# A change to a kernel

A Trainium2 kernel in raw Bass. Each change is traced through the code before it is run; then its result is given, and at the end why.

## The inputs

From the reference program:

~~~python
D_MODEL = 1024
BATCH = 1
SEQ = 512
DEPTH = 2
DEC_BATCH = 1
DEC_SEQ = 32
PAST_LEN = 256
CHUNK = 64
N_MIXERS = 2
N_A_LAYERS = (DEPTH + 1) // 2
N_B_LAYERS = DEPTH // 2
A_HEADS = 16
A_KV_HEADS = 4
A_GROUP = A_HEADS // A_KV_HEADS
A_HEAD_DIM = 64
WINDOW = 128
WIN_CHUNKS = WINDOW // CHUNK
B_HEADS = 8
B_HEAD_DIM = 64
B_Q_BLOCK = 128
N_GROUPS = 4
EXPERTS_PER_GROUP = 8
TOP_K_IN_GROUP = 2
D_EXPERT = 256
NORM_EPS = 1e-6
SUBLN_EPS = 1e-5
kernel_name = "hybrid_swa_sink_diffattn_hmoe_stream_step"
_drawn_inputs = setup_inputs
def setup_inputs(seed: int = 0) -> dict:
    key = jax.random.key(seed)
    ks = iter(jax.random.split(key, 32))
    f32 = jnp.float32
    def nrm(shape, scale):
        return jax.random.normal(next(ks), shape, f32) * scale
    a_w = (A_HEADS + 2 * A_KV_HEADS) * A_HEAD_DIM
    b_w = B_HEADS * 2 * B_HEAD_DIM
    a_len = min(WINDOW, PAST_LEN)
    G, E, F, D = N_GROUPS, EXPERTS_PER_GROUP, D_EXPERT, D_MODEL
    return {
        "x_prompt": nrm((BATCH, SEQ, D), 1.0),
        "x_sample": nrm((DEC_BATCH, DEC_SEQ, D), 1.0),
        "cache_a_k": nrm((N_A_LAYERS, DEC_BATCH, a_len, A_KV_HEADS, A_HEAD_DIM), 1.0),
        "cache_a_v": nrm((N_A_LAYERS, DEC_BATCH, a_len, A_KV_HEADS, A_HEAD_DIM), 1.0),
        "cache_b_k": nrm((N_B_LAYERS, DEC_BATCH, PAST_LEN, B_HEADS, 2 * B_HEAD_DIM), 1.0),
        "cache_b_v": nrm((N_B_LAYERS, DEC_BATCH, PAST_LEN, B_HEADS, 2 * B_HEAD_DIM), 1.0),
        "norm_mix": 1.0 + nrm((DEPTH, D), 0.01),
        "norm_ffn": 1.0 + nrm((DEPTH, D), 0.01),
        "norm_final": 1.0 + nrm((D,), 0.01),
        "w_a_qkv": nrm((N_A_LAYERS, D, a_w), D ** -0.5),
        "b_a_qkv": nrm((N_A_LAYERS, a_w), 0.02),
        "a_sinks": nrm((N_A_LAYERS, A_HEADS), 0.5),
        "w_a_o": nrm((N_A_LAYERS, A_HEADS * A_HEAD_DIM, D), (A_HEADS * A_HEAD_DIM) ** -0.5),
        "w_b_qkv": nrm((N_B_LAYERS, D, 3 * b_w), D ** -0.5),
        "b_lambda": nrm((N_B_LAYERS, 4, B_HEAD_DIM), 0.1),
        "b_subln": 1.0 + nrm((N_B_LAYERS, 2 * B_HEAD_DIM), 0.01),
        "w_b_o": nrm((N_B_LAYERS, b_w, D), b_w ** -0.5),
        "w_route_group": nrm((DEPTH, D, G), D ** -0.5),
        "b_route_group": nrm((DEPTH, G), 0.01),
        "w_route_expert": nrm((DEPTH, D, G * E), D ** -0.5),
        "b_route_expert": nrm((DEPTH, G * E), 0.01),
        "w_gate": nrm((DEPTH, G, E, D, F), D ** -0.5),
        "w_up": nrm((DEPTH, G, E, D, F), D ** -0.5),
        "w_down": nrm((DEPTH, G, E, F, D), F ** -0.5),
    }
def setup_inputs(seed=0):
    import zlib
    import numpy as np
    out = dict(_drawn_inputs(seed))
    spreads = {}
    factors = {'norm_final': 5.968, 'b_subln': 3.491, 'b_route_group': 3.032}
    for name, (base, spread) in spreads.items():
        noise = np.random.default_rng([zlib.crc32(name.encode()), seed]).standard_normal(out[name].shape)
        drawn = base * np.exp(spread * noise) if base else spread * noise
        out[name] = __import__('jax').numpy.asarray(drawn.astype(out[name].dtype))
    for name, factor in factors.items():
        out[name] = (out[name] * factor).astype(out[name].dtype)
    return out
~~~

## The kernel

This version passes the check below. Parts that the changes do not touch are left out, as marked.

~~~python
from contextlib import ExitStack
import numpy as np
import concourse.bass as bass
from concourse import mybir
F32 = mybir.dt.float32
I32 = mybir.dt.int32
U32 = mybir.dt.uint32
ALU = mybir.AluOpType
ACT = mybir.ActivationFunctionType
AX = mybir.AxisListType.X
D = 1024
SEQ, DEC, PAST = 512, 32, 256
CHUNK, WINDOW = 64, 128
N = SEQ + DEC
P = 128
KD = D // P
NT = 5
ROWS = [P, P, P, P, DEC]
COL = [P * t for t in range(NT)]
HALF_N = N // 2
A_HEADS, A_KV, HD = 16, 4, 64
A_GROUP = A_HEADS // A_KV
AQ, AKV = A_HEADS * HD, A_KV * HD
B_HEADS, BHD = 8, 128
SCALE = HD ** -0.5
LAM_INIT = 0.8 - 0.6 * float(np.exp(-0.3))
EPS, SUB_EPS = 1e-6, 1e-5
MASKED = 1e32
BIG = 1e30
G, EPG, F = 4, 8, 256
NE = G * EPG
CAP = 64
MAX_EXTRA = 17
KEY0 = 2048
OUT_HALF = D // 2
RING, SLOT = 6, 2048
A_STREAM0, A_SLOTS = 0, (AQ + 2 * AKV) // F + D // F
B_SLOTS = 3 * D // F + D // F
MOE_STREAM0 = [A_SLOTS, A_SLOTS + 3 * NE + B_SLOTS]
B_STREAM0 = A_SLOTS + 3 * NE
C_ID, C_REV, C_K1, C_K2, C_HALF, C_THR, C_IOTA, C_END = 0, 128, 160, 165, 170, 171, 179, 211
def a_slopes():
    return [float(np.float32(2.0 ** (-8.0 * (h + 1) / A_HEADS))) for h in range(A_HEADS)]
def b_slopes():
    return [float(np.float32(2.0 ** (-8.0 * (h + 1) / B_HEADS))) for h in range(B_HEADS)]
# ... lines 46 to 58 left out
    seen = (ka // CHUNK >= q // CHUNK) & (ka // CHUNK <= q // CHUNK + WINDOW // CHUNK)
# ... lines 60 to 62 left out
    seen = (kb - 3 * P) // CHUNK <= q // CHUNK
# ... lines 64 to 66 left out
    def __init__(self, sem):
        self.sem, self.n = sem, 0
    def __call__(self, eng, instruction):
        self.n += 1
        instruction.then_inc(self.sem, 1)
        eng.wait_ge(self.sem, self.n)
def build(nc, I, O):
    ctx = ExitStack()
    with ctx:
        program(nc, ctx, I, O)
def program(nc, ctx, I, O):
    def sb(name, shape, dt=F32):
        return ctx.enter_context(nc.sbuf_tensor(name, shape, dt))
    def sem(name):
        return ctx.enter_context(nc.semaphore(name))
    hn_dram = nc.dram_tensor("hn_scratch", [N, D], F32).ap()
    y2_dram = nc.dram_tensor("y2_scratch", [4 * N, OUT_HALF], F32).ap()
    ring = sb("ring", [P, RING, SLOT])
# ... lines 85 to 91 left out
    AREA = 29696
    area = sb("area", [P, AREA])
    def part(at, *shape):
        n = int(np.prod(shape))
        v = area[:, at:at + n]
        if len(shape) == 2:
            v = v.rearrange("p (a b) -> p a b", b=shape[1])
        if len(shape) == 3:
            v = v.rearrange("p (a b c) -> p a b c", b=shape[1], c=shape[2])
        return v
    qT = part(0, KD, N)
    R_K = KD * N
    kTa = part(R_K, A_KV, SEQ + WINDOW + DEC)
    kTb = part(R_K, B_HEADS, SEQ + PAST + DEC)
    R_V = R_K + B_HEADS * (SEQ + PAST + DEC)
    va = part(R_V, 6, AKV)
    vb = part(R_V, 7, D)
    R_TAB = R_V + 7 * D
    tabA = part(R_TAB, A_HEADS, 2 * P)
    tabB = part(R_TAB, B_HEADS, 4 * P)
    R_W = R_TAB + 4096
    dist_a = part(R_W, 2 * P)
    dist_b = part(R_W + 5120, 4 * P)
    kst = part(R_W + 512, 6, A_KV * 2 * HD)
    kca = part(R_W + 512 + 3072, AKV)
    kbt = part(R_W, NT, D)
    kcb = part(R_V, 2, D)
    E_A = [part(R_W + 1024 * i, 4, 2 * P) for i in range(3)]
    PT_A = [part(R_W + 3072 + 1024 * i, 4, 2, P) for i in range(2)]
    E_B = [part(R_W + 2048 * i, 4, 4 * P) for i in range(3)]
    PT_B = part(R_W + 6144, 2, 4, P)
    ON = [part(R_W + 7168 + 256 * i, 2, P) for i in range(2)]
    gbc = part(R_W, D)
    ynorm = [part(R_W + D * (1 + i), D) for i in range(2)]
    junk = part(R_W + 3 * D, D)
    xg = [part(1024 * i, D) for i in range(2)]
    xts = [part(2048 + 512 * i, KD, CAP) for i in range(2)]
    sil = [part(3072 + 256 * i, F) for i in range(2)]
    hmul = [part(3584 + 256 * i, F) for i in range(2)]
    hts = [part(4096 + 128 * i, 2, CAP) for i in range(2)]
    yout = [part(4352 + 512 * i, OUT_HALF) for i in range(2)]
    y2b = [part(5376 + 2048 * i, 2, D) for i in range(2)]
    ovw = part(9472, 3, SLOT)
    M0 = 15616
    rT = part(M0, N)
    lg = part(M0 + 544, NT, 36)
    keytab = part(M0 + 736, N)
# ... lines 139 to 142 left out
    gw = part(M0 + 2560, 2, 8)
    keytmp = part(M0 + 2576, N)
    ovs = part(M0 + 3120, 128)
    assert M0 + 3248 <= R_W
    idx_i = sb("idx_i", [P, 3, NE], I32)
    cur_i = sb("cur_i", [P, 8], I32)
    ov_i = sb("ov_i", [P, 8], I32)
    ov_u = sb("ov_u", [1, 8], U32)
    ss, rstd, pbase = small[:, 0:8], small[:, 8:16], small[:, 16:24]
# ... lines 152 to 160 left out
    lamb = bkv[:, 128:384].rearrange("p (a b) -> p a b", b=HD)
    ps = ctx.enter_context(nc.psum_tensor("ps", [P, 8, 512], F32))
    w_ready = [sem(f"w_ready{i}") for i in range(RING)]
    const_in = sem("const_in")
    passed = sem("passed")
    x_in = [sem(f"x_in{i}") for i in range(2)]
    bias_in = sem("bias_in")
# ... lines 168 to 176 left out
    k_out, v_out = sem("k_out"), sem("v_out")
    pool_own, dve_own, act_own = sem("pool_own"), sem("dve_own"), sem("act_own")
    q_mm, q_act, q_dve = sem("q_mm"), sem("q_act"), sem("q_dve")
    kv_mm, kv_sb, k_flip, k_sb = sem("kv_mm"), sem("kv_sb"), sem("k_flip"), sem("k_sb")
    cachek_sb = sem("cachek_sb")
    tab_ready = sem("tab_ready")
    at = {}
    for layer in "ab":
# ... lines 185 to 188 left out
    ptd = {c: sem(f"{c}_pt_dve") for c in "ab"}
# ... lines 190 to 195 left out
    ones = cst[:, C_REV + NE - 1:C_REV + NE]
    zeroed, ix_cur = sem("zeroed"), sem("ix_cur")
    ix_s = sem("ix_s")
    gath = [sem(f"gath{i}") for i in range(2)]
    scat = [sem(f"scat{i}") for i in range(2)]
    x_flip, x_sb, gu_mm, silu, h_sb, h_flip, ht_sb, d_mm, ye_sb = (
        sem("x_flip"), sem("x_sb"), sem("gu_mm"), sem("silu"), sem("h_sb"), sem("h_flip"), sem("ht_sb"),
        sem("d_mm"), sem("ye_sb"))
    ov = [{k: sem(f"ov{k}{l}") for k in ("count", "own", "pick", "mask", "list", "idx", "w", "gath", "xf", "xs", "gu",
                                         "silu", "h", "hf", "ht", "d", "y", "scat", "irow")} for l in range(2)]
    y2_in = [sem(f"y2_in{i}") for i in range(2)]
    def wait_apart(eng, s, value):
        eng.wait_ge(s, value)
        eng.sem_inc(passed, 1)
    def slot(n):
        return n % RING
    def landed(n):
        return 16 * (n // RING + 1)
    def slot_left(n):
        layer, i = (0, n) if n < A_SLOTS else (1, n - B_STREAM0)
        if i < 4:
            return q_mm, 8 * layer + 2 * i + 2
        n_kv = (2, 8)[layer]
        if i < 4 + n_kv:
            return kv_mm, 2 * NT * layer + NT * (i - 3)
        return o_mm, 4 * NT * layer + 4 * (NT - 1) + i - 3 - n_kv
    def a_unit(u):
        t, j = divmod(u, A_KV)
        if t == 0:
            return t, j, 0, P, P, [(0, P)]
        if t < 4:
            return t, j, (t - 1) * P, 2 * P, 0, [(t - 1, P), (t, P)]
        return t, j, SEQ, WINDOW + DEC, 0, [(4, P), (5, DEC)]
    def b_unit(u):
        t, hp = divmod(u, B_HEADS // 2)
        if t < 4:
            return t, hp, 0, P * (t + 1), (3 - t) * P, [(i, P) for i in range(t + 1)]
        return t, hp, SEQ, PAST + DEC, P, [(4, P), (5, P), (6, DEC)]
    UNITS = NT * 4
    def blk(kb, total):
        return min(P, total - kb * P)
    block = ctx.enter_context(nc.Block())
    @block.sync
    def _(sp):
        def load(n, src):
            sp.dma_start(ring[:, slot(n), :].rearrange("p (k f) -> p k f", f=src.shape[-1]), src) \
              .then_inc(w_ready[slot(n)], 16)
        def rows8(w, lo, hi):
            return w[:, lo:hi].rearrange("(p k) f -> p k f", k=KD)
        def rows128(w, lo, hi):
            return w[:, lo:hi].rearrange("(k p) f -> p k f", p=P)
# ... lines 247 to 250 left out
        gate = [I["w_gate"][l].rearrange("g e (p k) f -> (g e) p k f", k=KD) for l in range(2)]
        up = [I["w_up"][l].rearrange("g e (p k) f -> (g e) p k f", k=KD) for l in range(2)]
        down = [I["w_down"][l].rearrange("g e (c p) d -> (g e) p c d", p=P) for l in range(2)]
        def expert_loads(layer, e, n):
            own = NE * layer
            for j, w in enumerate((gate, up, down)):
                if isinstance(e, int):
                    sp.wait_ge(*slot_left(n + j - RING))
                elif j < 2:
                    sp.wait_ge(gu_mm, own + e - 1)
                else:
                    sp.wait_ge(d_mm, own + e - 1)
                src = w[layer][e] if isinstance(e, int) else w[layer][bass.ds(e, 1)].rearrange("o p k f -> p (o k) f")
                s = slot(n + j)
                sp.dma_start(ring[:, s, :].rearrange("p (k f) -> p k f", f=src.shape[-1]), src) \
                  .then_inc(w_ready[s], 16)
        def moe_loads(layer):
            base = MOE_STREAM0[layer]
            for e in range(2):
                expert_loads(layer, e, base + 3 * e)
            with sp.Fori(1, NE // 2) as i:
                for u in range(2):
                    expert_loads(layer, 2 * i + u, base + 3 * u)
            s = ov[layer]
            sp.wait_ge(s["count"], 1)
            extra = sp.value_load(ov_i[0:1, layer:layer + 1], min_val=0, max_val=MAX_EXTRA)
            with sp.If(extra > 0):
                with sp.Fori(0, extra) as o:
                    wait_apart(sp, s["pick"], o + 1)
                    e = sp.value_load(ov_u[0:1, 0:1], min_val=0, max_val=NE - 1)
                    for j, w in enumerate((gate, up, down)):
                        src = w[layer][bass.ds(e, 1)].rearrange("o p k f -> p (o k) f")
                        sp.dma_start(ovw[:, j, :].rearrange("p (k f) -> p k f", f=src.shape[-1]), src) \
                          .then_inc(s["w"], 16)
        for n in range(A_SLOTS):
            if n >= RING:
                sp.wait_ge(*slot_left(n - RING))
            load(n, a_src[n])
        moe_loads(0)
        for i in range(B_SLOTS):
            n = B_STREAM0 + i
            if i < RING:
                sp.wait_ge(d_mm if i % 3 == 2 else gu_mm, NE - 1 + i // 3)
            else:
                sp.wait_ge(*slot_left(n - RING))
            load(n, b_src[i])
        moe_loads(1)
    @block.gpsimd
    def _(pool):
        own = Link(pool_own)
        def bcast(dst, src, s):
            pool.dma_start(dst, src).then_inc(s, 16)
        def norm_small(n, rows=None):
            for t in range(NT):
                r = ROWS[t]
                pool.wait_ge(sumsq, NT * n + t + 1)
                own(pool, nc.gpsimd.tensor_scalar(pbase[:r, t:t + 1], ss[:r, t:t + 1], 1.0 / D, EPS, ALU.mult, ALU.add))
                nc.gpsimd.tensor_tensor(rstd[:r, t:t + 1], pbase[:r, t:t + 1], neghalf[:r, 0:1], ALU.pow) \
                    .then_inc(rstd_ready, 1)
                if rows and t > 0:
                    rows(t - 1)
            if rows:
                rows(NT - 1)
        def rows_out(n):
            def rows(t):
                r = ROWS[t]
                pool.wait_ge(y_ready, NT * n + t + 1)
                if n == 4:
                    dst = O[0][0, COL[t]:COL[t] + P, :] if t < 4 else O[1][0]
                else:
                    dst = hn_dram[COL[t]:COL[t] + r, :]
                pool.dma_start(dst, ynorm[t % 2][:r, :]).then_inc(y_out[t % 2], 16)
            norm_small(n, rows)
        def g_load(w, after=None):
            if after is not None:
                pool.wait_ge(*after)
            pool.dma_start(gbc, w.rearrange("(o d) -> o d", o=1).broadcast_to([P, D])).then_inc(g_in, 16)
        pool.dma_start(cst[:, :], I["const"]).then_inc(const_in, 16)
        g_load(I["norm_mix"][0])
# ... lines 330 to 342 left out
        for l in range(2):
            pool.dma_start(stage_g[:, l], I["w_route_group"][l].rearrange("(p k) g -> p k g", k=KD)).then_inc(router_in, 16)
            pool.dma_start(stage_e[:, l], I["w_route_expert"][l].rearrange("(p k) g -> p k g", k=KD)).then_inc(router_in, 16)
            pool.dma_start(brT[0:G, l:l + 1], I["b_route_group"][l].rearrange("(g o) -> g o", o=1),
                           allow_slow_non_contiguous=True).then_inc(router_in, 16)
            pool.dma_start(brT[G:G + NE, l:l + 1], I["b_route_expert"][l].rearrange("(g o) -> g o", o=1),
                           allow_slow_non_contiguous=True).then_inc(router_in, 16)
        pool.wait_ge(cache_a_in, 48)
        for h, slope in enumerate(a_slopes()):
# ... lines 352 to 376 left out
        def moe(layer):
            n = 1 + 2 * layer
            c0 = "ab"[layer]
            g_load(I["norm_ffn"][layer], (at[c0, "o"], UNITS))
            rows_out(n)
            for b in range(2):
                ins = nc.gpsimd.memset(xg[b], 0.0)
            own(pool, ins)
            for b in range(2):
                pool.wait_ge(y_out[b], 16 * (3, 2)[b] * (layer + 1))
            pool.wait_ge(r_idx, layer + 1)
            def pick(e, b):
                nc.gpsimd.tensor_copy(cur_i[:, 4 * b + 1:4 * b + 2], idx_i[:, 1, bass.ds(e, 1)]).then_inc(ix_cur, 1)
            def gather(e, b):
                wait_apart(pool, ix_cur, NE * layer + e + 1)
                nc.gpsimd.indirect_dma_start(xg[b][0:CAP, :], None, hn_dram,
                                             bass.IndirectOffsetOnAxis(ap=cur_i[0:CAP, 4 * b + 1:4 * b + 2], axis=0),
                                             bounds_check=N - 1, oob_is_err=False).then_inc(gath[b], 16)
            def copy_scatter_index(e, b):
                nc.gpsimd.tensor_copy(cur_i[:, 4 * b + 2:4 * b + 3], idx_i[:, 0, bass.ds(e, 1)]).then_inc(ix_s, 1)
            def scatter(e, b):
                pool.wait_ge(ye_sb, NE * layer + e + 1)
                wait_apart(pool, ix_s, NE * layer + e + 1)
                nc.gpsimd.indirect_dma_start(y2_dram,
                                             bass.IndirectOffsetOnAxis(ap=cur_i[:, 4 * b + 2:4 * b + 3], axis=0),
                                             yout[b], None, bounds_check=4 * N - 1, oob_is_err=False) \
                    .then_inc(scat[b], 16)
            for e in range(2):
                pick(e, e)
                gather(e, e)
            for e in range(2):
                copy_scatter_index(e, e)
                pool.wait_ge(x_flip, NE * layer + e + 1)
                pick(e + 2, e)
                gather(e + 2, e)
                scatter(e, e)
            with pool.Fori(1, NE // 2 - 1) as i:
                for b in range(2):
                    e = 2 * i + b
                    pool.wait_ge(scat[b], (NE // 2 * layer + i) * 16)
                    copy_scatter_index(e, b)
                    pool.wait_ge(x_flip, NE * layer + e + 1)
                    pick(e + 2, b)
                    gather(e + 2, b)
                    scatter(e, b)
            for b in range(2):
                e = NE - 2 + b
                pool.wait_ge(scat[b], (NE // 2 * layer + NE // 2 - 1) * 16)
                copy_scatter_index(e, b)
                scatter(e, b)
            s = ov[layer]
            for b in range(2):
                pool.wait_ge(scat[b], NE // 2 * (layer + 1) * 16)
            pool.wait_ge(s["count"], 1)
            extra = pool.value_load(ov_i[0:1, layer:layer + 1], min_val=0, max_val=MAX_EXTRA)
            with pool.If(extra > 0):
                with pool.Fori(0, extra) as o:
                    wait_apart(pool, s["idx"], o + 1)
                    nc.gpsimd.indirect_dma_start(xg[0][0:CAP, :], None, hn_dram,
                                                 bass.IndirectOffsetOnAxis(ap=ov_i[0:CAP, 4:5], axis=0),
                                                 bounds_check=N - 1, oob_is_err=False).then_inc(s["gath"], 16)
                    wait_apart(pool, s["y"], o + 1)
                    nc.gpsimd.indirect_dma_start(y2_dram,
                                                 bass.IndirectOffsetOnAxis(ap=ov_i[:, 5:6], axis=0),
                                                 yout[0], None, bounds_check=4 * N - 1, oob_is_err=False) \
                        .then_inc(s["scat"], 16)
        moe(0)
        g_load(I["norm_mix"][1], (hid_moe[0], NT))
# ... lines 445 to 447 left out
        for i in range(2):
            pool.dma_start(kcb[:, i, :], I["cache_b_k"][0, 0, P * i:P * i + P].rearrange("s h d -> s (h d)")) \
                .then_inc(cache_b_in, 16)
            pool.dma_start(vb[:, 4 + i, :], I["cache_b_v"][0, 0, P * i:P * i + P].rearrange("s h d -> s (h d)")) \
                .then_inc(cache_b_in, 16)
        pool.dma_start(dist_b, I["dist_b"]).then_inc(dist_b_in, 16)
        norm_small(2)
        pool.wait_ge(dist_b_in, 16)
# ... lines 456 to 459 left out
        for t in range(NT):
            dst = O[6][0, 0, COL[t]:COL[t] + P] if t < 4 else O[8][0, 0]
            pool.dma_start(dst.rearrange("s h d -> s (h d)"), kbt[:ROWS[t], t, :]).then_inc(k_out, 16)
        pool.wait_ge(kv_sb, 2 * NT + 8 * NT)
        for t in range(NT):
            dst = O[7][0, 0, COL[t]:COL[t] + P] if t < 4 else O[9][0, 0]
            pool.dma_start(dst.rearrange("s h d -> s (h d)"), vb[:ROWS[t], t if t < 4 else 6, :]).then_inc(v_out, 16)
        def rms(u):
            t = b_unit(u)[0]
            r = ROWS[t]
            pool.wait_ge(at["b", "sq"], u + 1)
            sm = st[u % 3]
            own(pool, nc.gpsimd.tensor_scalar(sm[:r, 22:24], sm[:r, 20:22], 1.0 / BHD, SUB_EPS, ALU.mult, ALU.add))
            nc.gpsimd.tensor_tensor(sm[:r, 24:26], sm[:r, 22:24], neghalf[:r, 0:2], ALU.pow).then_inc(at["b", "rms"], 1)
# ... lines 474 to 493 left out
        own = Link(act_own)
# ... lines 495 to 514 left out
        def xt_copy(n, t):
            r = ROWS[t]
            b = 2 * (t % 2)
            act.wait_ge(y_flip, NT * n + t + 1)
            nc.scalar.activation(xT[:, 0:4, COL[t]:COL[t] + r],
                                 ps[:, b, :].rearrange("p (k c) -> p k c", c=P)[:, :, 0:r], ACT.Copy).then_inc(xt_act, 1)
# ... lines 521 to 550 left out
        for step in range(UNITS + 2):
# ... lines 552 to 568 left out
            def x_copy(e, b):
                act.wait_ge(x_flip, NE * layer + e + 1)
                if not isinstance(e, int) or e >= 2 or layer:
                    act.wait_ge(gu_mm, NE * layer + e - 1)
                nc.scalar.activation(xts[b].rearrange("p k c -> p (k c)"), ps[:, 2 + b, :], ACT.Copy).then_inc(x_sb, 1)
            def silu_step(e, b):
                act.wait_ge(gu_mm, NE * layer + e + 1)
                if not isinstance(e, int) or e >= 2 or layer:
                    act.wait_ge(h_sb, NE * layer + e - 1)
                nc.scalar.activation(sil[b][CAP:P, :], ps[0:CAP, b, 0:F], ACT.Silu).then_inc(silu, 1)
# ... lines 579 to 629 left out
        for step in range(UNITS + 5):
# ... lines 631 to 666 left out
    def _(dve):
        own = Link(dve_own)
# ... lines 669 to 683 left out
            def xt_copy(t):
                r = ROWS[t]
                b = 2 * (t % 2) + 1
                dve.wait_ge(y_flip, NT * n + t + 1)
                nc.vector.tensor_copy(xT[:, 4:8, COL[t]:COL[t] + r],
                                      ps[:, b, :].rearrange("p (k c) -> p k c", c=P)[:, :, 0:r]).then_inc(xt_dve, 1)
# ... lines 690 to 703 left out
        def twice(x):
            return x.rearrange("p (h d) -> p h d", d=HD).unsqueeze(2).broadcast_to([x.shape[0], A_KV, 2, HD])
        def dup(i, r):
            return kst[:r, i, :].rearrange("p (h c d) -> p h c d", c=2, d=HD)
# ... lines 708 to 739 left out
        def bank_a(u, g):
            return 2 * (u % 2) + g % 2, (g // 2) * 2 * P
# ... lines 742 to 745 left out
        for step in range(UNITS + 3):
# ... lines 747 to 775 left out
        def residual(layer):
            for t in range(NT):
                r = ROWS[t]
                for s in range(4):
                    i = 4 * t + s
                    dve.wait_ge(o_mm, 4 * NT * layer + i + 1)
                    h = hid[:r, t, F * s:F * s + F]
                    ins = nc.vector.tensor_tensor(h, h, ps[:r, 4 + i % 4, 0:F], ALU.add)
                    ins.then_inc(hid_attn, 1)
        residual(0)
        def moe(layer):
# ... lines 787 to 799 left out
            def per_tile(i):
                return rs[:, i, 0:NT]
            def over(x, w):
                return x.unsqueeze(2).broadcast_to([P, NT, w])
# ... lines 804 to 817 left out
            def top(dst, best, free):
                own(dve, nc.vector.tensor_reduce(per_tile(best), em, AX, ALU.max))
                own(dve, nc.vector.tensor_tensor(rt[4], em, over(per_tile(best), NE), ALU.is_equal))
                own(dve, nc.vector.tensor_tensor(
                    rt[4], rt[4], cst[:, C_REV:C_REV + NE].unsqueeze(1).broadcast_to([P, NT, NE]), ALU.mult))
                own(dve, nc.vector.tensor_reduce(per_tile(free), rt[4], AX, ALU.max))
                own(dve, nc.vector.tensor_tensor(dst, rt[4], over(per_tile(free), NE), ALU.is_equal))
# ... lines 825 to 852 left out
            def top64(table):
                return [lambda r=r: nc.vector.max(topk[0:NE, 8 * r:8 * r + 8], table[0:NE, :]) for r in range(CAP // 8)], \
                       [lambda r=r: nc.vector.match_replace(table[0:NE, :], topk[0:NE, 8 * r:8 * r + 8],
                                                            table[0:NE, :], -1.0) for r in range(CAP // 8)]
# ... lines 857 to 868 left out
            def mult(e, b):
                dve.wait_ge(silu, NE * layer + e + 1)
                if not isinstance(e, int) or e >= 2 or layer:
                    dve.wait_ge(h_flip, NE * layer + e - 1)
                nc.vector.tensor_tensor(hmul[b][CAP:P, :], sil[b][CAP:P, :], ps[CAP:P, b, 0:F], ALU.mult) \
                    .then_inc(h_sb, 1)
            def ht_copy(e, b):
                dve.wait_ge(h_flip, NE * layer + e + 1)
                if not isinstance(e, int) or e >= 2 or layer:
                    dve.wait_ge(d_mm, NE * layer + e - 1)
                nc.vector.tensor_copy(hts[b].rearrange("p c q -> p (c q)"), ps[:, 4 + b, 0:2 * CAP]).then_inc(ht_sb, 1)
            def y_copy(e, b, count=None):
                dve.wait_ge(d_mm, NE * layer + e + 1)
                if count is not None:
                    dve.wait_ge(scat[b], count)
                nc.vector.tensor_copy(yout[b], ps[:, 6 + b, :]).then_inc(ye_sb, 1)
# ... lines 885 to 890 left out
            def two(i, before):
                mult(2 * i, 0)
                ht_copy(2 * i, 0)
                y_copy(2 * i - 1, 1, before)
                mult(2 * i + 1, 1)
                ht_copy(2 * i + 1, 1)
                y_copy(2 * i, 0, 16 * (half + i))
# ... lines 898 to 905 left out
            STEPS = 28
# ... lines 907 to 909 left out
                    def link(ins):
                        k[0] += 1
                        ins.then_inc(s["own"], 1)
                        wait_apart(dve, s["own"], o * STEPS + k[0])
# ... lines 914 to 918 left out
                    nc.vector.scalar_tensor_tensor(cnt, hot, float(-CAP), cnt, ALU.mult, ALU.add).then_inc(s["pick"], 1)
# ... lines 920 to 983 left out
        for step in range(UNITS + 5):
# ... lines 985 to 1031 left out
    def _(pe):
# ... lines 1033 to 1048 left out
        def ring_k(n):
            return ring[:, slot(n), :].rearrange("p (k f) -> p k f", f=F)
        def arrived(n):
            pe.wait_ge(w_ready[slot(n)], landed(n))
# ... lines 1053 to 1067 left out
        def rows_mm(bank, t, n):
            r = ROWS[t]
            for k in range(KD):
                ins = nc.tensor.matmul(ps[:r, bank, 0:F], xT[:, k, COL[t]:COL[t] + r], ring_k(n)[:, k, :],
                                       start=k == 0, stop=k == KD - 1)
            return ins
# ... lines 1074 to 1076 left out
        def flip_a(i, order):
            r = (P, P, P, P, DEC, P)[i]
            if order >= 2:
                pe.wait_ge(k_sb, order - 1)
            for j in range(A_KV):
                ins = nc.tensor.transpose(ps[:, 6 + order % 2, j * P:j * P + r], kst[:r, i, j * P:j * P + P], ident[:r, :r])
            ins.then_inc(k_flip, 1)
# ... lines 1084 to 1102 left out
        for step in range(UNITS + 3):
# ... lines 1104 to 1146 left out
        def out_proj(layer, n0):
            pe.wait_ge(at["ab"[layer], "o"], UNITS)
            for s in range(4):
                arrived(n0 + s)
            for t in range(NT):
                for s in range(4):
                    i = 4 * t + s
                    if i >= 4 or layer:
                        pe.wait_ge(hid_attn, 4 * NT * layer + i - 3)
                    rows_mm(4 + i % 4, t, n0 + s).then_inc(o_mm, 1)
        out_proj(0, 6)
        def moe(layer):
# ... lines 1159 to 1180 left out
            ins.then_inc(r_kflip, 1)
            pe.wait_ge(r_top, layer + 1)
            nc.tensor.transpose(ps[:, 6, 0:NE], topk[0:NE, :], ident[0:NE, 0:NE]).then_inc(r_tflip, 1)
            base = MOE_STREAM0[layer]
            def x_transpose(e, b, seen):
                pe.wait_ge(gath[b], seen)
                if not isinstance(e, int) or e >= 2 or layer:
                    wait_apart(pe, x_sb, NE * layer + e - 1)
                x = xg[b][0:CAP, :].rearrange("p (c k) -> p k c", k=KD)
                for k in range(KD):
                    ins = nc.tensor.transpose(ps[:, 2 + b, k * CAP:k * CAP + CAP], x[:, k, :], ident[0:CAP, 0:CAP])
                ins.then_inc(x_flip, 1)
            def gate_up(e, b, turn):
                pe.wait_ge(x_sb, NE * layer + e + 1)
                n = base + 3 * b
                for j in range(2):
                    pe.wait_ge(w_ready[slot(n + j)], 16 * ((n + j) // RING + 1 + turn))
                if not isinstance(e, int) or e >= 2 or layer:
                    pe.wait_ge(h_sb, NE * layer + e - 1)
                expert_gu(xts[b], ring_k(n), ring_k(n + 1), b).then_inc(gu_mm, 1)
            def expert_gu(x, wg, wu, bank):
                for k in range(KD):
                    nc.tensor.matmul(ps[0:CAP, bank, 0:F], x[:, k, :], wg[:, k, :], start=k == 0, stop=k == KD - 1)
                    ins = nc.tensor.matmul(ps[CAP:P, bank, 0:F], x[:, k, :], wu[:, k, :], start=k == 0, stop=k == KD - 1)
                return ins
            def expert_ht(h, bank):
                for c in range(2):
                    ins = nc.tensor.transpose(ps[:, bank, c * CAP:c * CAP + CAP], h[CAP:P, c * P:c * P + P],
                                              ident[CAP:P, CAP:P])
                return ins
            def expert_down(ht, wd, bank):
                for c in range(2):
                    nc.tensor.matmul(ps[0:CAP, bank, :], ht[:, c, :], wd[:, c, 0:OUT_HALF], start=c == 0, stop=c == 1)
                    ins = nc.tensor.matmul(ps[CAP:P, bank, :], ht[:, c, :], wd[:, c, OUT_HALF:D], start=c == 0, stop=c == 1)
                return ins
            def h_transpose(e, b):
                pe.wait_ge(h_sb, NE * layer + e + 1)
                if not isinstance(e, int) or e >= 2 or layer:
                    wait_apart(pe, ht_sb, NE * layer + e - 1)
                expert_ht(hmul[b], 4 + b).then_inc(h_flip, 1)
            def down(e, b, turn):
                pe.wait_ge(ht_sb, NE * layer + e + 1)
                n = base + 3 * b + 2
                pe.wait_ge(w_ready[slot(n)], 16 * (n // RING + 1 + turn))
                if not isinstance(e, int) or e >= 2 or layer:
                    pe.wait_ge(ye_sb, NE * layer + e - 1)
                expert_down(hts[b], ring[:, slot(n), :].rearrange("p (c d) -> p c d", d=D), 6 + b).then_inc(d_mm, 1)
            half = NE // 2 * layer
            pe.wait_ge(r_idx, layer + 1)
            x_transpose(0, 0, 16 * (half + 1))
            gate_up(0, 0, 0)
            x_transpose(1, 1, 16 * (half + 1))
            h_transpose(0, 0)
            gate_up(1, 1, 0)
            x_transpose(2, 0, 16 * (half + 2))
            down(0, 0, 0)
            h_transpose(1, 1)
            with pe.Fori(1, NE // 2 - 1) as i:
                gate_up(2 * i, 0, i)
                x_transpose(2 * i + 1, 1, 16 * (half + 1 + i))
                down(2 * i - 1, 1, i - 1)
                h_transpose(2 * i, 0)
                gate_up(2 * i + 1, 1, i)
                x_transpose(2 * i + 2, 0, 16 * (half + 2 + i))
                down(2 * i, 0, i)
                h_transpose(2 * i + 1, 1)
            last = NE // 2 - 1
            gate_up(NE - 2, 0, last)
            x_transpose(NE - 1, 1, 16 * (half + 1 + last))
            down(NE - 3, 1, last - 1)
            h_transpose(NE - 2, 0)
            gate_up(NE - 1, 1, last)
            down(NE - 2, 0, last)
            h_transpose(NE - 1, 1)
            down(NE - 1, 1, last)
            pe.wait_ge(s["count"], 1)
            pe.wait_ge(ye_sb, NE * (layer + 1))
            extra = pe.value_load(ov_i[0:1, layer:layer + 1], min_val=0, max_val=MAX_EXTRA)
            with pe.If(extra > 0):
                with pe.Fori(0, extra) as o:
                    wait_apart(pe, s["pick"], o + 1)
                    nc.tensor.matmul(ps[0:NE, 7, 0:1], ovs[0:1, 64:96], ident[0:1, 0:1], start=True, stop=True) \
                        .then_inc(s["mask"], 1)
                    pe.wait_ge(s["list"], o + 1)
                    nc.tensor.matmul(ps[:, 7, 8:9], topk[0:NE, :], ovs[0:NE, 96:97], start=True, stop=True) \
                        .then_inc(s["irow"], 1)
                    wait_apart(pe, s["gath"], 16 * (o + 1))
                    x = xg[0][0:CAP, :].rearrange("p (c k) -> p k c", k=KD)
                    for k in range(KD):
# ... lines 1270 to 1273 left out
                    wv = ovw[:, :, :].rearrange("p j (k f) -> p j k f", f=F)
                    expert_gu(xts[0], wv[:, 0], wv[:, 1], 0).then_inc(s["gu"], 1)
                    wait_apart(pe, s["h"], o + 1)
                    expert_ht(hmul[0], 4).then_inc(s["hf"], 1)
                    pe.wait_ge(s["ht"], o + 1)
                    expert_down(hts[0], ovw[:, 2, :].rearrange("p (c d) -> p c d", d=D), 6).then_inc(s["d"], 1)
        moe(0)
        norm(2)
# ... lines 1282 to 1313 left out
        for step in range(UNITS + 5):
# ... lines 1315 to 1365 left out
_INS = ["x_prompt", "x_sample", "cache_a_k", "cache_a_v", "cache_b_k", "cache_b_v", "norm_mix", "norm_ffn", "norm_final",
        "w_a_qkv", "b_a_qkv", "a_sinks", "w_a_o", "w_b_qkv", "b_lambda", "b_subln", "w_b_o", "w_route_group",
        "b_route_group", "w_route_expert", "b_route_expert", "w_gate", "w_up", "w_down"]
_OUTS = [(1, SEQ, D), (1, DEC, D), (1, 1, WINDOW, A_KV, HD), (1, 1, WINDOW, A_KV, HD), (1, 1, WINDOW, A_KV, HD),
         (1, 1, WINDOW, A_KV, HD), (1, 1, SEQ, B_HEADS, BHD), (1, 1, SEQ, B_HEADS, BHD), (1, 1, DEC, B_HEADS, BHD),
         (1, 1, DEC, B_HEADS, BHD)]
def kernel(**inputs):
# ... lines 1373 to 1375 left out
    arrays, I = {}, {}
    const, dist_a, dist_b = shape_constants()
    given = {name: np.ascontiguousarray(inputs[name]) for name in _INS}
    given.update(const=const, dist_a=dist_a, dist_b=dist_b)
    for name, a in given.items():
        arrays[f"in_{name}"] = a
        I[name] = nc.dram_tensor(f"in_{name}", a.shape, mybir.dt.from_np(a.dtype), kind="ExternalInput").ap()
    O = [nc.dram_tensor(f"out_{i}", list(s), F32, kind="ExternalOutput").ap() for i, s in enumerate(_OUTS)]
# ... lines 1384 to 1387 left out
~~~

## The check

Each version is built for the chip and then run in the instruction-level simulator with its race detector on. The run must end, and the outputs must be finite and agree with the reference within bounds. A version can fail by a data race, a semaphore race, a deadlock, NaN or inf, wrong values, a read of memory that it has not written, or a refusal by the build. The simulator fills memory that was never written with NaN and refuses most reads of bytes that still belong to an earlier tile.

## Change 1, to the kernel above

~~~diff
--- before.py
+++ after.py
@@ -36,8 +36,10 @@
 RING, SLOT = 6, 2048
 A_STREAM0, A_SLOTS = 0, (AQ + 2 * AKV) // F + D // F
 B_SLOTS = 3 * D // F + D // F
-MOE_STREAM0 = [A_SLOTS, A_SLOTS + 3 * NE + B_SLOTS]
-B_STREAM0 = A_SLOTS + 3 * NE
+DEEP = 4
+MOE_STREAMS = RING * NE // DEEP
+B_STREAM0 = A_SLOTS + MOE_STREAMS
+MOE_STREAM0 = [A_SLOTS, B_STREAM0 + B_SLOTS]
 C_ID, C_REV, C_K1, C_K2, C_HALF, C_THR, C_IOTA, C_END = 0, 128, 160, 165, 170, 171, 179, 211
 def a_slopes():
     return [float(np.float32(2.0 ** (-8.0 * (h + 1) / A_HEADS))) for h in range(A_HEADS)]
@@ -111,7 +113,7 @@
     tabB = part(R_TAB, B_HEADS, 4 * P)
     R_W = R_TAB + 4096
     dist_a = part(R_W, 2 * P)
-    dist_b = part(R_W + 5120, 4 * P)
+    dist_b = part(R_W + 5632, 4 * P)
     kst = part(R_W + 512, 6, A_KV * 2 * HD)
     kca = part(R_W + 512 + 3072, AKV)
     kbt = part(R_W, NT, D)
@@ -121,18 +123,23 @@
     E_B = [part(R_W + 2048 * i, 4, 4 * P) for i in range(3)]
     PT_B = part(R_W + 6144, 2, 4, P)
     ON = [part(R_W + 7168 + 256 * i, 2, P) for i in range(2)]
-    gbc = part(R_W, D)
-    ynorm = [part(R_W + D * (1 + i), D) for i in range(2)]
-    junk = part(R_W + 3 * D, D)
-    xg = [part(1024 * i, D) for i in range(2)]
-    xts = [part(2048 + 512 * i, KD, CAP) for i in range(2)]
-    sil = [part(3072 + 256 * i, F) for i in range(2)]
-    hmul = [part(3584 + 256 * i, F) for i in range(2)]
-    hts = [part(4096 + 128 * i, 2, CAP) for i in range(2)]
-    yout = [part(4352 + 512 * i, OUT_HALF) for i in range(2)]
-    y2b = [part(5376 + 2048 * i, 2, D) for i in range(2)]
-    ovw = part(9472, 3, SLOT)
-    M0 = 15616
+    R_N = R_W + 1024
+    gbc = part(R_N, D)
+    ynorm = [part(R_N + D * (1 + i), D) for i in range(2)]
+    junk = part(R_N + 3 * D, D)
+    xg = [part(1024 * i, D) for i in range(DEEP)]
+    M1 = DEEP * D
+    xts = [part(M1 + 512 * i, KD, CAP) for i in range(2)]
+    sil = [part(M1 + 1024 + 256 * i, F) for i in range(2)]
+    hmul = [part(M1 + 1536 + 256 * i, F) for i in range(2)]
+    hts = [part(M1 + 2048 + 128 * i, 2, CAP) for i in range(2)]
+    yout = [part(M1 + 2304 + 512 * i, OUT_HALF) for i in range(2)]
+    M0 = M1 + 3328
+    R_X = M0 + 3248
+    extra_slots = part(R_X, RING, SLOT)
+    assert R_X + RING * SLOT <= R_N
+    ovw = part(R_X, 3, SLOT)
+    y2b = [part(R_X + 3 * SLOT + 2 * D * i, 2, D) for i in range(2)]
     rT = part(M0, N)
     lg = part(M0 + 544, NT, 36)
     keytab = part(M0 + 736, N)
@@ -143,9 +150,8 @@
     gw = part(M0 + 2560, 2, 8)
     keytmp = part(M0 + 2576, N)
     ovs = part(M0 + 3120, 128)
-    assert M0 + 3248 <= R_W
     idx_i = sb("idx_i", [P, 3, NE], I32)
-    cur_i = sb("cur_i", [P, 8], I32)
+    cur_i = sb("cur_i", [P, DEEP + 2], I32)
     ov_i = sb("ov_i", [P, 8], I32)
     ov_u = sb("ov_u", [1, 8], U32)
     ss, rstd, pbase = small[:, 0:8], small[:, 8:16], small[:, 16:24]
@@ -161,6 +167,7 @@
     lamb = bkv[:, 128:384].rearrange("p (a b) -> p a b", b=HD)
     ps = ctx.enter_context(nc.psum_tensor("ps", [P, 8, 512], F32))
     w_ready = [sem(f"w_ready{i}") for i in range(RING)]
+    x_ready = [sem(f"x_ready{i}") for i in range(RING)]
     const_in = sem("const_in")
     passed = sem("passed")
     x_in = [sem(f"x_in{i}") for i in range(2)]
@@ -196,7 +203,7 @@
     ones = cst[:, C_REV + NE - 1:C_REV + NE]
     zeroed, ix_cur = sem("zeroed"), sem("ix_cur")
     ix_s = sem("ix_s")
-    gath = [sem(f"gath{i}") for i in range(2)]
+    gath = [sem(f"gath{i}") for i in range(DEEP)]
     scat = [sem(f"scat{i}") for i in range(2)]
     x_flip, x_sb, gu_mm, silu, h_sb, h_flip, ht_sb, d_mm, ye_sb = (
         sem("x_flip"), sem("x_sb"), sem("gu_mm"), sem("silu"), sem("h_sb"), sem("h_flip"), sem("ht_sb"),
@@ -211,6 +218,12 @@
         return n % RING
     def landed(n):
         return 16 * (n // RING + 1)
+    def expert_slot(layer, u, j, turn):
+        if u < DEEP // 2:
+            n = MOE_STREAM0[layer] + 3 * u + j
+            return ring[:, slot(n), :], w_ready[slot(n)], 16 * (n // RING + 1 + turn)
+        n = 3 * (u - DEEP // 2) + j
+        return extra_slots[:, n, :], x_ready[n], 16 * (NE // DEEP * layer + 1 + turn)
     def slot_left(n):
         layer, i = (0, n) if n < A_SLOTS else (1, n - B_STREAM0)
         if i < 4:
@@ -251,26 +264,24 @@
         gate = [I["w_gate"][l].rearrange("g e (p k) f -> (g e) p k f", k=KD) for l in range(2)]
         up = [I["w_up"][l].rearrange("g e (p k) f -> (g e) p k f", k=KD) for l in range(2)]
         down = [I["w_down"][l].rearrange("g e (c p) d -> (g e) p c d", p=P) for l in range(2)]
-        def expert_loads(layer, e, n):
-            own = NE * layer
+        def expert_loads(layer, turn, u):
+            e = DEEP * turn + u
             for j, w in enumerate((gate, up, down)):
-                if isinstance(e, int):
-                    sp.wait_ge(*slot_left(n + j - RING))
-                elif j < 2:
-                    sp.wait_ge(gu_mm, own + e - 1)
+                if not isinstance(turn, int):
+                    sp.wait_ge(d_mm if j == 2 else gu_mm, NE * layer + e - DEEP + 1)
+                elif u < DEEP // 2:
+                    sp.wait_ge(*slot_left(MOE_STREAM0[layer] + 3 * u + j - RING))
                 else:
-                    sp.wait_ge(d_mm, own + e - 1)
+                    sp.wait_ge(at["ab"[layer], "o"], UNITS)
                 src = w[layer][e] if isinstance(e, int) else w[layer][bass.ds(e, 1)].rearrange("o p k f -> p (o k) f")
-                s = slot(n + j)
-                sp.dma_start(ring[:, s, :].rearrange("p (k f) -> p k f", f=src.shape[-1]), src) \
-                  .then_inc(w_ready[s], 16)
+                dst, landed_sem, _ = expert_slot(layer, u, j, 0)
+                sp.dma_start(dst.rearrange("p (k f) -> p k f", f=src.shape[-1]), src).then_inc(landed_sem, 16)
         def moe_loads(layer):
-            base = MOE_STREAM0[layer]
-            for e in range(2):
-                expert_loads(layer, e, base + 3 * e)
-            with sp.Fori(1, NE // 2) as i:
-                for u in range(2):
-                    expert_loads(layer, 2 * i + u, base + 3 * u)
+            for u in range(DEEP):
+                expert_loads(layer, 0, u)
+            with sp.Fori(1, NE // DEEP) as i:
+                for u in range(DEEP):
+                    expert_loads(layer, i, u)
             s = ov[layer]
             sp.wait_ge(s["count"], 1)
             extra = sp.value_load(ov_i[0:1, layer:layer + 1], min_val=0, max_val=MAX_EXTRA)
@@ -290,7 +301,7 @@
         for i in range(B_SLOTS):
             n = B_STREAM0 + i
             if i < RING:
-                sp.wait_ge(d_mm if i % 3 == 2 else gu_mm, NE - 1 + i // 3)
+                sp.wait_ge(d_mm if i % 3 == 2 else gu_mm, NE - DEEP + 1 + i // 3)
             else:
                 sp.wait_ge(*slot_left(n - RING))
             load(n, b_src[i])
@@ -379,51 +390,46 @@
             c0 = "ab"[layer]
             g_load(I["norm_ffn"][layer], (at[c0, "o"], UNITS))
             rows_out(n)
-            for b in range(2):
-                ins = nc.gpsimd.memset(xg[b], 0.0)
+            for x in xg:
+                ins = nc.gpsimd.memset(x, 0.0)
             own(pool, ins)
             for b in range(2):
                 pool.wait_ge(y_out[b], 16 * (3, 2)[b] * (layer + 1))
             pool.wait_ge(r_idx, layer + 1)
-            def pick(e, b):
-                nc.gpsimd.tensor_copy(cur_i[:, 4 * b + 1:4 * b + 2], idx_i[:, 1, bass.ds(e, 1)]).then_inc(ix_cur, 1)
-            def gather(e, b):
+            def gather(e, u):
+                nc.gpsimd.tensor_copy(cur_i[:, u:u + 1], idx_i[:, 1, bass.ds(e, 1)]).then_inc(ix_cur, 1)
                 wait_apart(pool, ix_cur, NE * layer + e + 1)
-                nc.gpsimd.indirect_dma_start(xg[b][0:CAP, :], None, hn_dram,
-                                             bass.IndirectOffsetOnAxis(ap=cur_i[0:CAP, 4 * b + 1:4 * b + 2], axis=0),
-                                             bounds_check=N - 1, oob_is_err=False).then_inc(gath[b], 16)
-            def copy_scatter_index(e, b):
-                nc.gpsimd.tensor_copy(cur_i[:, 4 * b + 2:4 * b + 3], idx_i[:, 0, bass.ds(e, 1)]).then_inc(ix_s, 1)
-            def scatter(e, b):
+                nc.gpsimd.indirect_dma_start(xg[u][0:CAP, :], None, hn_dram,
+                                             bass.IndirectOffsetOnAxis(ap=cur_i[0:CAP, u:u + 1], axis=0),
+                                             bounds_check=N - 1, oob_is_err=False).then_inc(gath[u], 16)
+            def scatter(e, b, before):
+                if before is not None:
+                    pool.wait_ge(scat[b], before)
+                c = DEEP + b
+                nc.gpsimd.tensor_copy(cur_i[:, c:c + 1], idx_i[:, 0, bass.ds(e, 1)]).then_inc(ix_s, 1)
                 pool.wait_ge(ye_sb, NE * layer + e + 1)
                 wait_apart(pool, ix_s, NE * layer + e + 1)
-                nc.gpsimd.indirect_dma_start(y2_dram,
-                                             bass.IndirectOffsetOnAxis(ap=cur_i[:, 4 * b + 2:4 * b + 3], axis=0),
+                nc.gpsimd.indirect_dma_start(y2_dram, bass.IndirectOffsetOnAxis(ap=cur_i[:, c:c + 1], axis=0),
                                              yout[b], None, bounds_check=4 * N - 1, oob_is_err=False) \
                     .then_inc(scat[b], 16)
-            for e in range(2):
-                pick(e, e)
-                gather(e, e)
-            for e in range(2):
-                copy_scatter_index(e, e)
-                pool.wait_ge(x_flip, NE * layer + e + 1)
-                pick(e + 2, e)
-                gather(e + 2, e)
-                scatter(e, e)
-            with pool.Fori(1, NE // 2 - 1) as i:
-                for b in range(2):
-                    e = 2 * i + b
-                    pool.wait_ge(scat[b], (NE // 2 * layer + i) * 16)
-                    copy_scatter_index(e, b)
+            half = NE // 2 * layer
+            def step(turn, u, last=False):
+                e = DEEP * turn + u
+                if not last:
                     pool.wait_ge(x_flip, NE * layer + e + 1)
-                    pick(e + 2, b)
-                    gather(e + 2, b)
-                    scatter(e, b)
-            for b in range(2):
-                e = NE - 2 + b
-                pool.wait_ge(scat[b], (NE // 2 * layer + NE // 2 - 1) * 16)
-                copy_scatter_index(e, b)
-                scatter(e, b)
+                    gather(e + DEEP, u)
+                before = half + DEEP // 2 * turn + u // 2
+                first = isinstance(turn, int) and turn == 0 and u < 2
+                scatter(e, u % 2, None if first else 16 * before)
+            for u in range(DEEP):
+                gather(u, u)
+            for u in range(DEEP):
+                step(0, u)
+            with pool.Fori(1, NE // DEEP - 1) as i:
+                for u in range(DEEP):
+                    step(i, u)
+            for u in range(DEEP):
+                step(NE // DEEP - 1, u, last=True)
             s = ov[layer]
             for b in range(2):
                 pool.wait_ge(scat[b], NE // 2 * (layer + 1) * 16)
@@ -1181,23 +1187,26 @@
             ins.then_inc(r_kflip, 1)
             pe.wait_ge(r_top, layer + 1)
             nc.tensor.transpose(ps[:, 6, 0:NE], topk[0:NE, :], ident[0:NE, 0:NE]).then_inc(r_tflip, 1)
-            base = MOE_STREAM0[layer]
-            def x_transpose(e, b, seen):
-                pe.wait_ge(gath[b], seen)
+            def x_transpose(turn, u):
+                e, b = DEEP * turn + u, u % 2
+                pe.wait_ge(gath[u], 16 * (NE // DEEP * layer + 1 + turn))
                 if not isinstance(e, int) or e >= 2 or layer:
                     wait_apart(pe, x_sb, NE * layer + e - 1)
-                x = xg[b][0:CAP, :].rearrange("p (c k) -> p k c", k=KD)
+                x = xg[u][0:CAP, :].rearrange("p (c k) -> p k c", k=KD)
                 for k in range(KD):
                     ins = nc.tensor.transpose(ps[:, 2 + b, k * CAP:k * CAP + CAP], x[:, k, :], ident[0:CAP, 0:CAP])
                 ins.then_inc(x_flip, 1)
-            def gate_up(e, b, turn):
+            def gate_up(turn, u):
+                e, b = DEEP * turn + u, u % 2
                 pe.wait_ge(x_sb, NE * layer + e + 1)
-                n = base + 3 * b
+                w = []
                 for j in range(2):
-                    pe.wait_ge(w_ready[slot(n + j)], 16 * ((n + j) // RING + 1 + turn))
+                    where, landed_sem, value = expert_slot(layer, u, j, turn)
+                    pe.wait_ge(landed_sem, value)
+                    w.append(where.rearrange("p (k f) -> p k f", f=F))
                 if not isinstance(e, int) or e >= 2 or layer:
                     pe.wait_ge(h_sb, NE * layer + e - 1)
-                expert_gu(xts[b], ring_k(n), ring_k(n + 1), b).then_inc(gu_mm, 1)
+                expert_gu(xts[b], w[0], w[1], b).then_inc(gu_mm, 1)
             def expert_gu(x, wg, wu, bank):
                 for k in range(KD):
                     nc.tensor.matmul(ps[0:CAP, bank, 0:F], x[:, k, :], wg[:, k, :], start=k == 0, stop=k == KD - 1)
@@ -1213,46 +1222,37 @@
                     nc.tensor.matmul(ps[0:CAP, bank, :], ht[:, c, :], wd[:, c, 0:OUT_HALF], start=c == 0, stop=c == 1)
                     ins = nc.tensor.matmul(ps[CAP:P, bank, :], ht[:, c, :], wd[:, c, OUT_HALF:D], start=c == 0, stop=c == 1)
                 return ins
-            def h_transpose(e, b):
+            def h_transpose(turn, u):
+                e, b = DEEP * turn + u, u % 2
                 pe.wait_ge(h_sb, NE * layer + e + 1)
                 if not isinstance(e, int) or e >= 2 or layer:
                     wait_apart(pe, ht_sb, NE * layer + e - 1)
                 expert_ht(hmul[b], 4 + b).then_inc(h_flip, 1)
-            def down(e, b, turn):
+            def down(turn, u):
+                e, b = DEEP * turn + u, u % 2
                 pe.wait_ge(ht_sb, NE * layer + e + 1)
-                n = base + 3 * b + 2
-                pe.wait_ge(w_ready[slot(n)], 16 * (n // RING + 1 + turn))
+                where, landed_sem, value = expert_slot(layer, u, 2, turn)
+                pe.wait_ge(landed_sem, value)
                 if not isinstance(e, int) or e >= 2 or layer:
                     pe.wait_ge(ye_sb, NE * layer + e - 1)
-                expert_down(hts[b], ring[:, slot(n), :].rearrange("p (c d) -> p c d", d=D), 6 + b).then_inc(d_mm, 1)
-            half = NE // 2 * layer
+                expert_down(hts[b], where.rearrange("p (c d) -> p c d", d=D), 6 + b).then_inc(d_mm, 1)
+            def step(turn, u, last=False):
+                gate_up(turn, u)
+                if not last:
+                    x_transpose(*((turn, u + 1) if u < DEEP - 1 else (turn + 1, 0)))
+                if not (isinstance(turn, int) and turn == 0 and u == 0):
+                    down(*((turn, u - 1) if u else (turn - 1, DEEP - 1)))
+                h_transpose(turn, u)
             pe.wait_ge(r_idx, layer + 1)
-            x_transpose(0, 0, 16 * (half + 1))
-            gate_up(0, 0, 0)
-            x_transpose(1, 1, 16 * (half + 1))
-            h_transpose(0, 0)
-            gate_up(1, 1, 0)
-            x_transpose(2, 0, 16 * (half + 2))
-            down(0, 0, 0)
-            h_transpose(1, 1)
-            with pe.Fori(1, NE // 2 - 1) as i:
-                gate_up(2 * i, 0, i)
-                x_transpose(2 * i + 1, 1, 16 * (half + 1 + i))
-                down(2 * i - 1, 1, i - 1)
-                h_transpose(2 * i, 0)
-                gate_up(2 * i + 1, 1, i)
-                x_transpose(2 * i + 2, 0, 16 * (half + 2 + i))
-                down(2 * i, 0, i)
-                h_transpose(2 * i + 1, 1)
-            last = NE // 2 - 1
-            gate_up(NE - 2, 0, last)
-            x_transpose(NE - 1, 1, 16 * (half + 1 + last))
-            down(NE - 3, 1, last - 1)
-            h_transpose(NE - 2, 0)
-            gate_up(NE - 1, 1, last)
-            down(NE - 2, 0, last)
-            h_transpose(NE - 1, 1)
-            down(NE - 1, 1, last)
+            x_transpose(0, 0)
+            for u in range(DEEP):
+                step(0, u)
+            with pe.Fori(1, NE // DEEP - 1) as i:
+                for u in range(DEEP):
+                    step(i, u)
+            for u in range(DEEP):
+                step(NE // DEEP - 1, u, last=u == DEEP - 1)
+            down(NE // DEEP - 1, DEEP - 1)
             pe.wait_ge(s["count"], 1)
             pe.wait_ge(ye_sb, NE * (layer + 1))
             extra = pe.value_load(ov_i[0:1, layer:layer + 1], min_val=0, max_val=MAX_EXTRA)
~~~

### Trace

1. The hunks, in order.
- Stream constants: `DEEP = 4`, `MOE_STREAMS = 48`, `B_STREAM0 = 58`, `MOE_STREAM0 = [10, 74]`.
- `dist_b` moves to `R_W + 5632`.
- `gbc`, `ynorm`, `junk` move up by 1024. `xg` becomes four buffers. The MoE scratch, `M0`, `ovw` and `y2b` move, and `extra_slots` is new.
- `cur_i` shrinks to 6 columns; `x_ready[6]` is new and `gath` becomes four.
- `expert_slot` maps u=0,1 to `ring` and u=2,3 to `extra_slots`.
- SP: expert loads by turn, and new waits before the B loads.
- Pool: four memsets, `gather`, `scatter`, `step`.
- PE: `x_transpose`, `gate_up`, `h_transpose`, `down`, `step`.

2. Area map, in floats per partition. `R_K=4352`, `R_V=10752`, `R_TAB=17920`, `R_W=22016`, `R_N=23040`. `xg` is 0..4096, `xts` 4096..5120, `sil` to 5632, `hmul` to 6144, `hts` to 6400, `yout` to 7424, and `M0=7424`. The routing data ends at 10672, which is `R_X`. Six slots end at 22960, below 23040, so the new assert holds. `junk` ends at 27136 and `ON` still ends at 29696, equal to `AREA`. The area does not grow.

3. Do `dist_b` and the norm buffers collide? `dist_b` is 27648..28160. The norm buffers end at 27136, `kbt` at 27136, and `PT_B` starts at 28160. It still lies under `E_B[2]`, as its old place did. That layout is sound.

4. Ring phase. In layer 0, streams 10..15 use slots 4,5,0,1,2,3. Slot 4 takes loads 4 and 10, then turns 1..7: nine loads. B stream 58 is slot 4 and `landed(58)=16*10`, the tenth load. Slot 3 takes streams 3, 9, 15 and seven turns, ten in all. B stream 63 waits for 16*11. In layer 1, streams 74..79 recycle 68..73, i.e. i=10..15, and `slot_left` gives kv_mm for 10 and 11 and o_mm for 12..15. The counts agree.

5. Reuse of weight slots. At turn 1, u=0, e=4: gate and up wait for `gu_mm >= 32*layer+1`, expert 0 done, and down waits for `d_mm` at the same value. At turn 7, u=3, e=31: the count is 28, expert 27. The first B loads wait for 29 with i=0..2 and 30 with i=3..5, experts 28 and 29, the last two in the ring. Each reload follows its last reader.

6. Can a wait on `x_ready` be met by another load? PE asks for `16*(8*layer+1+turn)`. The next load on that semaphore is issued only after the matmul that needed the previous one, so one DMA is in flight per semaphore. The Trainium skill (DMA: Bandwidth & Descriptors) warns about two in flight on one; the waits in step 5 exclude that.

7. Gathers. The first four fill `xg[0..3]`. Pool step e waits for `x_flip >= 32*layer+e+1`, then loads expert e+4 into the same buffer. That flip already waited on `gath[u]`, so the DMA has read its index column and PE has read the rows. Turn 0 asks for 16, turn 3 for 64, turn 7 for 128 in layer 0; layer 1 starts at 144. The picks count 1..32 without a gap: 4 first, 4*7 in steps, none in the last turn.

8. Scatters. e=2 waits for `scat[0] >= 16`; e=13 (turn 3, u=1) waits for 96 after six odd experts; e=31 waits for 240 after fifteen. Only experts 0 and 1 skip the wait, and at layer 1 the end-of-layer waits have already run on Pool. Columns 4 and 5 are separate from gather columns 0..3 and fit the six-column tile.

9. PE order: flip 0; then gate 0, flip 1, h 0; gate 1, flip 2, down 0, h 1; gate 2, flip 3, down 1, h 2. Turn 0, u=3 flips expert 4. Fori covers turns 1..6; its last trip flips expert 28. The tail flips 29, 30, 31 and ends with `down(7, 3)`. Every expert gets one of each, with banks by u%2, equal to e%2.

10. Deadlock? Scatter e needs down e, which PE issues after flip e+2. That gather was issued in the preamble for e<2, otherwise at Pool step e-2, before the blocking scatter. SP turn 1 waits only on expert 0, whose weights arrived in the preamble. The initial wait on `at[...,"o"]` needs no expert load. No cycle appears.

11. `ovw` now lies over extra slots 0..2, whose last user is expert 30. SP writes it only after `pick` from the DVE overflow loop, which stands after the pipeline on the DVE. Whether the last `y_copy` calls sit between is in the left-out moe lines. `y2b` is 16816..20912, slots 3 and 4, last read by expert 31. Its loads are also left out, but they must read scattered rows, and scatter 31 follows `ye_sb` and `d_mm`.

12. Early overwrite of attention data. `extra_slots` covers `va`, `vb` and the tables, and the first write waits for `at[...,"o"]` at UNITS. Compute reads of V feed those units, so they precede. The `v_out` DMAs also read `vb`, and Pool issuing them is not completion. SP has no printed `v_out` wait. Old `M0+1280..3248`, 16896..18864, also covered `vb[6]`, so some `v_out` wait must exist in left-out lines; whether it precedes the last "o" is not printed. This stays open.

13. `kca` is 25600..25856. It was under `junk` and is now under `ynorm[1]` (25088..26112). Its load and preceding wait are in left-out lines, so whether the last PE read of tile 3 is ordered before it is also open. The MoE norms use 23040..27136, above slot 5's end.

14. The memset over 0..4096 covers `qT`; Pool has waited for UNITS in `g_load` first. `cur_i`, idx reads and the gathers keep legal operands: SBUF to SBUF on Pool, no PSUM.

15. Layer 1 reload: `kcb` and `vb[4..5]` follow Pool's wait `(hid_moe[0], NT)`, after the final `y2b` reads of layer 0. `vb[5]` ends at 16896 and meets `y2b[0]` by 80 floats, covered by that wait.

16. Forecast: printed counts, slots and orders all close. The riskiest new access is SP's early write to `extra_slots`; `sp.wait_ge(at["ab"[layer], "o"], UNITS)` closes it for compute reads. The outgoing `v_out` reads and the `kca` overlap are the residual race risks, resting on left-out waits. A pass is somewhat likelier than a data race.

Verdict before the run: it passes the check (chance of passing: 57 in 100).

### Result

The version failed with a data race.

~~~text
RaceCondition: Single-core race (core 0)
WRITE(area) without proper synchronization with prior op READ(area) that updates v_out to 16, but this WRITE only waited on v_out >= 0. Both are SDMA packets (numbered per (queue, engine) ring, over the whole run, in the order their producers registered them): prior is packets on SWDGE queue 0 (qPoolDynamic) engines 0,1,2,3,4,5,6,7,8,9,10,11,12,13,14,15 (#105 on engine 0); current is packets on HWDGE queue of SP (qSPDynamicHW) engines 0,1,2,3,4,5,6,7,8,9,10,11,12,13,14,15 (#128 on engine 0): different DMA queues, and nothing but a waited semaphore orders packets across queues. Remedy: wait the [cut]
Prior Instruction I-902 :  PL DMACopy wait:S[kv_sb]>=50 out=[dt.float32@out_7_set:[[1024, 128], [1, 1024]]] in=[dt.float32@area_set+10752:[[29696, 128], [1, 1024]]] queue=qPoolDynamic mode=Copy oob_is_err=True cce_op=AluOpType.bypass single_packet=False ant_dge_precooked=False  update:S[v_out]+=16
Current Instruction I-237 :  SP DMACopy wait:S[b_o]>=20 out=[dt.float32@area_set+10672:[[29696, 128], [1, 2048]]] in=[dt.float32@in_w_gate_set+8912896:[[2048, 128], [1, 2048]]] queue=qSPDynamicHW mode=Copy oob_is_err=True cce_op=AluOpType.bypass single_packet=False ant_dge_precooked=True  update:S[x_ready0]+=16
~~~

## Trying a fix

Step 12 found it: I-902 reads `vb` (area+10752) for out_7 and raises `v_out` to 16, while I-237 writes slot 0 (area+10672 on) after only `b_o` >= 20. SP needs all five reads, `v_out` >= 80, before its first layer-1 write there.

~~~diff
--- before.py
+++ after.py
@@ -274,4 +274,6 @@
                 else:
                     sp.wait_ge(at["ab"[layer], "o"], UNITS)
+                    if layer:
+                        sp.wait_ge(v_out, 16 * NT)
                 src = w[layer][e] if isinstance(e, int) else w[layer][bass.ds(e, 1)].rearrange("o p k f -> p (o k) f")
                 dst, landed_sem, _ = expert_slot(layer, u, j, 0)
~~~

Five `v_out` DMAs add 16 each, so 80 means every `vb` read is complete, and later extra-slot loads follow in SP order. No cycle forms: Pool issues them before the `rms` work that `b_o` needs. Slot 5 also meets `kbt`, up to 22960, but the earlier `E_B[0]` writes cover those bytes and likely already wait for `k_out`. The other risk is a later fault in layer 1 or the overflow path; a pass is much likelier. Chance of passing: 86 in 100.

The patched version passed the check.

The pass confirms that holding SP until `v_out` reaches 80 removes the race; the patched version was not run on a chip. It cures the fault and keeps the four-deep pipeline; the layer-1 loads for u=2,3, and whatever SP issues after them, start only once the V output has completed. That `E_B[0]` writes wait for `k_out` is a guess at left-out lines, marked likely. The pass reported no race over `kbt`; for SP's slot 5 load the `v_out` wait may itself order the `k_out` reads: the `k_out` DMAs stand earlier on the same Pool queue, and within one ring a later packet's write comes after an earlier packet's read.

## Why change 1 failed

DMAs on different queues are not ordered by themselves, and a waited completion semaphore orders them; the rule is from the Trainium skill (DMA: Bandwidth & Descriptors) and the message. Before the change the expert pipeline's weights went only to the separate `ring`, and SP wrote over `vb[0]` only through `ovw`, after `pick`. A chip has no such guarantee either: a late read would send weights out as V.

The trace in hindsight. Step 12 reached the exact place, then softened it with "some `v_out` wait must exist in left-out lines" and left it open; step 16 forecast a pass. The "must" goes too far: because of the same order within one ring, a completion wait on a later Pool DMA, such as `g_in` or `y_out`, could have ordered the old overwrites without any `v_out` wait.

What went unchecked is where such a wait would have to stand. The attention buffers printed (`E_B`, `PT_B`, `ON`) start at `R_W` or later, clear of `vb`. Of the printed buffers written after attention in the old layout, `ovw` and the block at `M0` lay over `vb`. A wait that protects those can stand after `"o"`, on another engine, where it does not hold SP's new early load.

Step 12 also named only V. Slot 5 is 20912..22960 and covers the start of `kbt` at 22016, which `k_out` DMAs read. The patched version adds no wait on `k_out` and passed.

Step 10 is wrong in "SP turn 1 waits only on expert 0": the count is `NE * layer + e - DEEP + 1`, so load u of turn 1 waits on expert u. All four have their weights from the preamble, so its conclusion stands. At layer 1 the wait on `"o"` does rest on layer 0's expert loads, but SP issues those earlier. Step 14 calls the gathers SBUF to SBUF; they read `hn_dram`, and only the index copies go from SBUF to SBUF.

The `kca` overlap of step 13 stands unchanged in the patched version, which passed, so it was no fault to the checker.

To carry over. When a change writes a region earlier than before, list every outgoing DMA that still reads that region and find a completion wait that precedes the new write, unless the write's packets follow the read's in the same rings; a count of finished compute does not by itself supply it. Ask which overwrite an assumed existing wait served, and whether the new write comes before it.
